# A change to a kernel

A Trainium2 kernel in Tile. Each change is traced through the code before it is run; then its result is given, and at the end why.

## The reference

~~~python
import jax, jax.numpy as jnp
from jax import lax
import numpy as np
D_MODEL = 1024
BATCH = 1
SEQ = 1024
DEPTH = 2
N_MIXERS = 2
N_ATTN_LAYERS = (DEPTH + 1) // 2
N_HGRN_LAYERS = DEPTH // 2
ATTN_HEAD_DIM = 64
ATTN_HEADS = D_MODEL // ATTN_HEAD_DIM
DILATED_PATTERNS = ((128, 1), (512, 4), (2048, 16))
N_GROUPS = len(DILATED_PATTERNS)
ROPE_THETA = 10000.0
HGRN_EXPAND = 128
HGRN_HEADS = D_MODEL // HGRN_EXPAND
HGRN_DK = HGRN_EXPAND
HGRN_DV = D_MODEL // HGRN_HEADS
HGRN_CHUNK = 64
D_FF = 4 * D_MODEL
LN_EPS = 1e-5
RMS_EPS = 1e-6
DEEPNORM_ALPHA = (2 * DEPTH) ** 0.25
DEEPNORM_BETA = (8 * DEPTH) ** -0.25
kernel_name = 'hybrid_dilated_attn_hgrn2_deepnorm'
F32 = jnp.float32
def layer_norm(x, g, b):
    xf = x.astype(F32)
    mu = jnp.mean(xf, axis=-1, keepdims=True)
    var = jnp.mean(jnp.square(xf - mu), axis=-1, keepdims=True)
    return ((xf - mu) * lax.rsqrt(var + LN_EPS) * g.astype(F32) + b.astype(F32)).astype(x.dtype)
def rotary(x, pos):
    e = x.shape[-1]
    half = e // 2
    inv = ROPE_THETA ** (-jnp.arange(half, dtype=F32) * (2.0 / e))
    ang = pos.astype(F32)[:, None] * inv[None, :]
    cos = jnp.cos(ang)[None, :, None, :]
    sin = jnp.sin(ang)[None, :, None, :]
    xf = x.astype(F32)
    x1, x2 = xf[..., :half], xf[..., half:]
    return jnp.concatenate([x1 * cos - x2 * sin, x2 * cos + x1 * sin], axis=-1).astype(x.dtype)
def dilated_window_attention(q, k, v, window, dilation):
    B, S, H, E = q.shape
    blk = window // dilation
    span = dilation * blk
    s_pad = -(-S // span) * span
    n = s_pad // dilation
    nb = n // blk
    pad = ((0, 0), (0, s_pad - S), (0, 0), (0, 0))
    def to_blocks(t):
        t = jnp.pad(t, pad).reshape(B, n, dilation, H, E).transpose(0, 2, 1, 3, 4)
        return t.reshape(B * dilation, nb, blk, H, E)
    def with_prev(t):
        prev = jnp.pad(t, ((0, 0), (1, 0), (0, 0), (0, 0), (0, 0)))[:, :-1]
        return jnp.concatenate([prev, t], axis=2)
    qb, kb, vb = to_blocks(q), to_blocks(k), to_blocks(v)
    kk, vv = with_prev(kb), with_prev(vb)
    s = jnp.einsum('znqhe,znkhe->znhqk', qb, kk).astype(F32) * (E ** -0.5)
    qi = jnp.arange(blk)[:, None]
    kj = jnp.arange(2 * blk)[None, :]
    dist = qi + blk - kj
    in_band = (dist >= 0) & (dist <= blk)
    kabs = jnp.arange(nb)[:, None, None] * blk + kj[None] - blk
    valid = in_band[None] & (kabs >= 0)
    s = jnp.where(valid[None, :, None], s, -jnp.inf)
    m = jnp.max(s, axis=-1, keepdims=True)
    p = jnp.exp(s - m)
    l = jnp.sum(p, axis=-1, keepdims=True)
    o = jnp.einsum('znhqk,znkhe->znqhe', (p / l).astype(v.dtype), vv)
    lse = (m + jnp.log(l))[..., 0].transpose(0, 1, 3, 2)
    def from_blocks(t):
        t = t.reshape(B, dilation, n, *t.shape[3:]).swapaxes(1, 2)
        return t.reshape(B, s_pad, *t.shape[3:])[:, :S]
    return from_blocks(o), from_blocks(lse)
def dilated_attention_mixer(x, w_in, w_out):
    B, S, _ = x.shape
    proj = (x @ w_in).reshape(B, S, N_GROUPS, 3, ATTN_HEADS, ATTN_HEAD_DIM)
    pos = jnp.arange(S)
    outs, lses = [], []
    for g, (window, dilation) in enumerate(DILATED_PATTERNS):
        q = rotary(proj[:, :, g, 0], pos)
        k = rotary(proj[:, :, g, 1], pos)
        o, lse = dilated_window_attention(q, k, proj[:, :, g, 2], window, dilation)
        outs.append(o)
        lses.append(lse)
    wts = jax.nn.softmax(jnp.stack(lses, axis=0), axis=0)
    o = jnp.einsum('gbsh,gbshe->bshe', wts, jnp.stack(outs, axis=0).astype(F32))
    return o.reshape(B, S, ATTN_HEADS * ATTN_HEAD_DIM).astype(x.dtype) @ w_out
def forget_lower_bounds(lb_logits):
    c = jnp.cumsum(jax.nn.softmax(lb_logits.astype(F32), axis=0), axis=0)
    return c - c[0]
def hgrn2_mixer(x, w_in, w_out, norm_g, lb):
    B, S, _ = x.shape
    H, K, V, C = HGRN_HEADS, HGRN_DK, HGRN_DV, HGRN_CHUNK
    nc = S // C
    q_raw, f_raw, i_raw = jnp.split(x @ w_in, [H * K, 2 * H * K], axis=-1)
    z = f_raw.astype(F32)
    log_f = jnp.logaddexp(jnp.log(lb), jnp.log1p(-lb) + jax.nn.log_sigmoid(z))
    key = (1.0 - lb) * jax.nn.sigmoid(-z)
    q = jax.nn.silu(q_raw.astype(F32))
    v = i_raw.astype(F32)
    def chunks(t, d):
        return t.reshape(B, nc, C, H, d).transpose(0, 3, 1, 2, 4)
    q, key, log_f, v = chunks(q, K), chunks(key, K), chunks(log_f, K), chunks(v, V)
    b = jnp.cumsum(log_f, axis=3)
    q_dec = q * jnp.exp(b)
    k_dec = key * jnp.exp(-b)
    causal = jnp.tril(jnp.ones((C, C), dtype=bool))
    a = jnp.where(causal, jnp.einsum('bhcid,bhcjd->bhcij', q_dec, k_dec), 0.0)
    o_intra = jnp.einsum('bhcij,bhcje->bhcie', a, v)
    b_last = b[:, :, :, -1:, :]
    kv = jnp.einsum('bhcjd,bhcje->bhcde', key * jnp.exp(b_last - b), v)
    chunk_decay = jnp.exp(b_last[:, :, :, 0, :])
    def step(state, inp):
        dec, kv_c = inp
        return dec[..., None] * state + kv_c, state
    s0 = jnp.zeros((B, H, K, V), F32)
    _, states = lax.scan(step, s0, (jnp.moveaxis(chunk_decay, 2, 0), jnp.moveaxis(kv, 2, 0)))
    o_inter = jnp.einsum('bhcid,cbhde->bhcie', q_dec, states)
    o = (o_intra + o_inter).transpose(0, 2, 3, 1, 4).reshape(B, S, H, V)
    o = o * lax.rsqrt(jnp.mean(o * o, axis=-1, keepdims=True) + RMS_EPS) * norm_g.astype(F32).reshape(H, V)
    return o.reshape(B, S, H * V).astype(x.dtype) @ w_out
def squared_relu_mlp(x, w_up, w_down):
    return jnp.square(jax.nn.relu(x @ w_up)) @ w_down
def setup_inputs(seed: int = 0) -> dict:
    key = jax.random.key(seed)
    ks = jax.random.split(key, 13)
    d_attn_in = N_GROUPS * 3 * ATTN_HEADS * ATTN_HEAD_DIM
    d_attn_out = ATTN_HEADS * ATTN_HEAD_DIM
    d_hgrn_in = 2 * HGRN_HEADS * HGRN_DK + HGRN_HEADS * HGRN_DV
    d_hgrn_out = HGRN_HEADS * HGRN_DV
    nrm = lambda k, shape, scale: jax.random.normal(k, shape, F32) * scale
    return {
        'x': nrm(ks[0], (BATCH, SEQ, D_MODEL), 1.0),
        'attn_w_in': nrm(ks[1], (N_ATTN_LAYERS, D_MODEL, d_attn_in), D_MODEL ** -0.5),
        'attn_w_out': nrm(ks[2], (N_ATTN_LAYERS, d_attn_out, D_MODEL), d_attn_out ** -0.5 * DEEPNORM_BETA),
        'hgrn_w_in': nrm(ks[3], (N_HGRN_LAYERS, D_MODEL, d_hgrn_in), D_MODEL ** -0.5),
        'hgrn_w_out': nrm(ks[4], (N_HGRN_LAYERS, d_hgrn_out, D_MODEL), d_hgrn_out ** -0.5 * DEEPNORM_BETA),
        'hgrn_norm_g': 1.0 + nrm(ks[5], (N_HGRN_LAYERS, d_hgrn_out), 0.02),
        'lb_logits': nrm(ks[6], (DEPTH, HGRN_HEADS * HGRN_DK), 0.1),
        'ln_mix_g': 1.0 + nrm(ks[7], (DEPTH, D_MODEL), 0.02),
        'ln_mix_b': nrm(ks[8], (DEPTH, D_MODEL), 0.02),
        'ln_ffn_g': 1.0 + nrm(ks[9], (DEPTH, D_MODEL), 0.02),
        'ln_ffn_b': nrm(ks[10], (DEPTH, D_MODEL), 0.02),
        'ffn_w_up': nrm(ks[11], (DEPTH, D_MODEL, D_FF), D_MODEL ** -0.5),
        'ffn_w_down': nrm(ks[12], (DEPTH, D_FF, D_MODEL), D_FF ** -0.5 * DEEPNORM_BETA),
    }
def reference(x, attn_w_in, attn_w_out, hgrn_w_in, hgrn_w_out, hgrn_norm_g, lb_logits,
              ln_mix_g, ln_mix_b, ln_ffn_g, ln_ffn_b, ffn_w_up, ffn_w_down):
    lbs = forget_lower_bounds(lb_logits)
    for i in range(DEPTH):
        j = i // N_MIXERS
        if i % N_MIXERS == 0:
            y = dilated_attention_mixer(x, attn_w_in[j], attn_w_out[j])
        else:
            y = hgrn2_mixer(x, hgrn_w_in[j], hgrn_w_out[j], hgrn_norm_g[j], lbs[i])
        x = layer_norm(DEEPNORM_ALPHA * x + y, ln_mix_g[i], ln_mix_b[i])
        y = squared_relu_mlp(x, ffn_w_up[i], ffn_w_down[i])
        x = layer_norm(DEEPNORM_ALPHA * x + y, ln_ffn_g[i], ln_ffn_b[i])
    return x
_drawn_inputs = setup_inputs
def setup_inputs(seed=0):
    import zlib
    import numpy as np
    out = dict(_drawn_inputs(seed))
    spreads = {}
    factors = {'hgrn_norm_g': 60.239, 'lb_logits': 8.0}
    for name, (base, spread) in spreads.items():
        noise = np.random.default_rng([zlib.crc32(name.encode()), seed]).standard_normal(out[name].shape)
        drawn = base * np.exp(spread * noise) if base else spread * noise
        out[name] = __import__('jax').numpy.asarray(drawn.astype(out[name].dtype))
    for name, factor in factors.items():
        out[name] = (out[name] * factor).astype(out[name].dtype)
    return out
~~~

## The kernel

This version passes the check below. Parts that the changes do not touch are left out, as marked.

~~~python
import math
from contextlib import ExitStack
import concourse.bass as bass
import concourse.tile as tile
from concourse import mybir
from concourse.masks import make_identity
from concourse._compat import with_exitstack
F32 = mybir.dt.float32
F32R = mybir.dt.float32r
U8 = mybir.dt.uint8
AF = mybir.ActivationFunctionType
ALU = mybir.AluOpType
AX = mybir.AxisListType
P = 128
D = 1024
S = 1024
NK = D // P
HD = 64
NPAIR = 8
DIL = (1, 4, 16)
GORD = (2, 1, 0)
NG = 3
FF = 4096
NFF = FF // P
ALPHA = 4 ** 0.25
LN_EPS = 1e-5
RMS_EPS = 1e-6
CH = 64
# ... lines 29 to 35 stand in the diff
EARLY = (2, 0)
NAHEAD = 8
NSTAY = 4
LATE = (2, 2, 2, 1)
LOADUP = 6
SPLITUP = 3
SPLITAH = 5
HOLD = 5
LOADDN = 8
SPLITDN = 2
SPLIT3 = 4
SHIFT = 4
AHEADDN = 4
LOADW = 8
# ... lines 50 to 58 stand in the diff
VISITS = {(2, 1): ((3, 8), (11, 14), (15, 18)), (0, 2): ((3, 6), (8, 11), (13, 18)),
          (1, 0): ((3, 6), (8, 11), (12, 15), (17, 20))}
VISITS_END = {(2, 1): ((3, 7), (10, 13), (14, 17)), (0, 2): ((5, 8), (9, 12), (13, 18)),
              (1, 0): ((6, 9), (11, 14), (15, 17), (18, 20))}
ROPE = {(2, 1): (((-5, -3, -2, -1), (4, 7, 7, 8)), ((-2, 0, 1, 2), (5, 8, 9, 9))),
        (0, 2): (((-5, -3, -2, -1), (4, 7, 8, 8)), ((-2, 0, 1, 2), (5, 10, 11, 11))),
        (1, 0): (((-5, -3, -2, -1), (4, 8, 8, 8)), ((-2, 0, 1, 2), (5, 10, 11, 11)))}
ROPE_END = {(0, 2): (((-3, -1, 0, 0), (3, 4, 5, 5)), ((-1, 1, 2, 3), (4, 7, 8, 9))),
            (1, 0): (((-4, -1, -1, -1), (2, 5, 6, 6)), ((-1, 3, 4, 4), (4, 7, 8, 9)))}
MIXING = (3, 4, 7, 8, 9, 11, 12)
MIXING_LATE = (4, 5, 11, 12, 13, 14, 15)
MIXING_HELD = (6, 7, 9, 10, 10, 12, 12)
MIXING_END = (3, 4, 5, 6, 7, 8, 9)
MIXED = (14, 17)
@with_exitstack
def trunk_kernel(
    ctx: ExitStack,
    tc: tile.TileContext,
    x: bass.AP,
    xT: bass.AP,
    w_attn: bass.AP,
    w_attn_out: bass.AP,
    w_hgrn: bass.AP,
    w_hgrn_i: bass.AP,
    w_hgrn_out: bass.AP,
    hgrn_g: bass.AP,
    lb_logits: bass.AP,
    ln_mix_g: bass.AP,
    ln_mix_b: bass.AP,
    ln_ffn_g: bass.AP,
    ln_ffn_b: bass.AP,
    w_up: bass.AP,
    w_down: bass.AP,
    cos_t: bass.AP,
    sin_t: bass.AP,
    masks: bass.AP,
    cmask: bass.AP,
    smask: bass.AP,
    out: bass.AP,
):
# ... lines 99 to 108 left out
    def bank(tag, name):
        if tag == "mm":
            tag = f"mm{mm_next[0] % 3}"
            mm_next[0] += 1
        return ps.tile([P, 512], F32, name=name, tag=tag, bufs={"s": 2, "pt": 2}.get(tag, 1))
# ... lines 114 to 168 left out
    def proj(w, xs):
        wh = w[0].rearrange("p (k c) -> p k c", c=P)
        wl = w[1].rearrange("p (k c) -> p k c", c=P)
        o = bank("mm", "pmm")
# ... lines 173 to 213 left out
    def z_tr(z, tags=("pt", "pt")):
        out_ = []
        for j in range(2):
            pt = bank(tags[j], "lnpt")
# ... lines 218 to 294 left out
    def attention(pre):
# ... lines 296 to 304 left out
        pairs = [[(block(u, 1), block(u, 0)) if kind == "qk" else (block(u + 1, 2), block(u, 2))
                  for kind, u in items] for items in groups]
        ORDERS = ((2, 1, 6, 7, 4, 5, 3), (3, 5, 1, 6, 7, 4, 2))
        seq = [(gi, i, j) for gi in range(len(groups)) for i in ORDERS[gi % 2] for j in range(len(groups[gi]))]
        begin_of = [min(n for n, q in enumerate(seq) if q[0] == gi) for gi in range(len(groups))] + [len(seq)]
# ... lines 310 to 352 left out
        def get_T(m, n):
# ... lines 354 to 363 left out
            if i == STAYS:
                opT[m] = opT[ORDERS[0].index(STAYS)]
# ... lines 366 to 378 left out
        def load_w(n):
            if n >= len(seq):
                return
            gi, i, j = seq[n]
            if gi == 0 and i in (2, 1):
                c = R if i == 2 else L
                if i == 2:
                    raw[gi, j, 0] = U("wa")
                nc.sync.dma_start(raw[gi, j, 0][:, c], w_attn[pairs[gi][j][0]][:, c])
                return
            for half in {1: (0,), 2: (0,), 6: (0, 1), 7: (0, 1), 3: (0, 1), 5: (1,), 4: (1,)}[i]:
                if (gi, j, half) not in raw:
                    raw[gi, j, half] = U("w" + "ab"[half])
                    nc.sync.dma_start(raw[gi, j, half], w_attn[pairs[gi][j][half]])
        comb = {}
        def split_w_(n):
            if n >= len(seq):
                return
            gi, i, j = seq[n]
# ... lines 398 to 425 left out
        def back_first(n):
            return n < len(seq) and seq[n][1] == 3 and seq[n][0] % 2
        def sums_ahead(n):
            for k in (n, n + 2):
                if back_first(k):
                    gi, _, j = seq[k]
# ... lines 432 to 460 left out
        class Inner:
# ... lines 462 to 479 left out
            def qk(self, c):
                qT, kT = res[self.u, 0], res[self.u, 1]
                if self.g == 2:
                    for half, bl in enumerate(self.halves(c)):
                        sb = bank("pt" if half else "s", "s")
# ... lines 485 to 494 left out
                for half, bl in enumerate(self.halves(c)):
                    sb = [bank("pt" if half else "s", "s") for _ in range(2)]
# ... lines 497 to 533 left out
            def ptr(self, c, other=False):
                kept = None
                for k, bl in enumerate(self.banks(c)):
                    p = self.at_.pop(bl)
                    w = 512 if len(bl) > 1 or self.prev(bl[0]) else 256
                    pt = bank("pt" if k in ((1, 2) if other else (1,) if self.g == 2 else (2, 3)) else "s", "ppt")
# ... lines 540 to 550 left out
            def vtrans(self, j, where="o"):
# ... lines 552 to 554 left out
                pt = bank(where, "vpt")
# ... lines 556 to 561 left out
            def pv(self, c):
# ... lines 563 to 566 left out
                if g == 2:
                    o = [bank(tag, "o") for tag in ("o", "pt")]
# ... lines 569 to 581 left out
                for b in self.chunks[c]:
                    if b % 4 == 0:
                        o = bank("o", "o")
# ... lines 585 to 601 left out
            def stats(self):
                pt = bank("o", "mpt")
# ... lines 604 to 660 left out
        def combine_mul(pr, og):
            v = nc.vector
            halves = [slice(hb * 512, hb * 512 + 512) for hb in range(2)]
            for g in GORD:
                for c in halves:
# ... lines 666 to 668 left out
                    if g != GORD[0]:
                        v.tensor_add(og[g][:, c], og[g][:, c], og[GORD[GORD.index(g) - 1]][:, c])
                    yield
                del fs[pr, g]
            if pr < SPILL[0]:
                nc.gpsimd.dma_start(ond[0, pr], og[GORD[2]])
                oN.append(ond[0, pr])
            else:
                oN.append(og[GORD[2]])
        fs = {}
        oN = []
        fill = {}
        def at(slot, f, first=False):
            fill.setdefault(slot, []).insert(0 if first else len(fill.get(slot, [])), f)
# ... lines 683 to 689 left out
        def product(n):
            gi, i, j = seq[n]
            back = gi % 2
            begin, end = (i in (3, 5, 1, 2), i in (3, 5, 4, 2)) if back else (i in (2, 1, 5), i in (2, 4, 3))
            if begin:
                acc[j] = bank("mm", "pmm")
# ... lines 696 to 704 left out
            kind, u = groups[gi][j]
            tv = kind == "v"
# ... lines 707 to 715 left out
            ex, ey = ep.get(kx), ep.get(ky)
# ... lines 717 to 761 left out
        def m_of(n):
            return seq[n][0] * 7 + ORDERS[seq[n][0] % 2].index(seq[n][1])
# ... lines 764 to 781 left out
        pend = []
        muls = {}
        def visit_a(u, c):
            while pend:
                pend.pop(0)()
            inner[u].qk(c)
        def visit_b(u, c, halves):
# ... lines 789 to 794 left out
            if not w.hold:
                pend.append(lambda: w.pv(c))
# ... lines 797 to 804 left out
        def begin_mix(pr):
            steps = combine(pr, ml[pr])
            muls[pr] = [lambda: next(steps, None)] * NMIX
            m_ = combine_mul(pr, ogs[pr])
            muls[pr] += [lambda: next(m_, None)] * 6
            tails[pr] = lambda: next(m_, None)
        tails, visits, turning = {}, [], set()
        for gi, items in enumerate(groups):
            us = [u for kind, u in items if kind == "qk"]
# ... lines 814 to 816 left out
            kind = tuple(units[u][1] for u in us)
            todo = [(u, c) for u in us for c in range(1 if units[u][1] == 2 else 2)]
            short = us[0] >= len(units) - 6
            for (u, c), (a, b) in zip(todo, (VISITS_END if short else VISITS)[kind]):
                visits.append((base + a, base + b, u, c))
            for j, u in enumerate(us):
                for t in range(2):
                    for step, n in enumerate((ROPE_END if us[0] >= len(units) - 4 else ROPE)[kind][t][j]):
# ... lines 825 to 829 left out
        for gi, items in enumerate(groups):
            for kind, u in items:
                if kind == "v":
# ... lines 833 to 870 left out
        next(first)
        load_w(0)
        for _ in first:
            pass
        load_w(1)
        load_w(2)
        get_T(0, 0)
        for n, b in enumerate(("11", "12", "22")):
            for _ in load_x(b):
                pass
            if n == 1:
                for k in range(3, 6):
                    load_w(k)
        for n in range(6, LOADW):
            load_w(n)
# ... lines 886 to 891 left out
        for n in range(len(seq)):
            gi, i, j = seq[n]
            for k in (n + LOADW, n + LOADW + 2):
                if k == n + LOADW or back_first(k):
                    load_w(k)
# ... lines 897 to 902 left out
            if n == len(seq) - 2 * PREA - 3:
                early = pre(oN)
            if n >= len(seq) - 2 * PREA - 1:
                next(early, None)
# ... lines 907 to 914 left out
            if n in KEEP:
                keep_T(KEEP.index(n) + 2)
# ... lines 917 to 948 left out
        return oN, lists, {DVE: last_low[0]}
    class Out:
        def __init__(self, w_dram, name, mixer):
            self.w_dram, self.name, self.mixer = w_dram, name, mixer
            self.w, self.raw, self.xo = {}, {}, [None, None]
        def load_w(self, k):
            raw = U("wor")
            self.w[k] = (U("woh", F32R), U("wol", F32R), raw)
            self.split_w(k, 0)
        def pre_steps(self, oN):
            for k in range(PREA):
                self.load(k, oN, 0)
                raw = U("wor")
                self.w[k] = (None, None, raw)
                nc.sync.dma_start(raw[:, :512], self.w_dram[k][:, :512])
            def steps():
                for k in range(PREA):
                    raw = self.w[k][2]
                    hi, lo = U("woh", F32R), U("wol", F32R)
                    self.w[k] = hi, lo, raw
                    split(raw[:, :512], hi[:, :512], lo[:, :512])
                    yield
                    self.split_k(k, 0)
                    yield
            return steps()
        def split_w(self, k, dm):
            hi, lo, raw = self.w[k]
            c = slice(dm * 512, dm * 512 + 512)
            nc.sync.dma_start(raw[:, c], self.w_dram[k][:, c])
            split(raw[:, c], hi[:, c], lo[:, c])
            if dm == 1:
                self.w[k] = (hi, lo)
        def load(self, k, oN, h):
            if k >= SPILL[self.mixer]:
                self.raw[k] = oN[k]
                return
            self.raw[k] = U("onr")
            c = slice(h * 512, h * 512 + 512)
            nc.sync.dma_start(self.raw[k][:, c], oN[k][:, c])
        def split_k(self, k, h):
# ... lines 989 to 1000 stand in the diff
        xo = pr.xo
        name = pr.name
        split_k = pr.split_k
        for k in range(NK):
            a[k] = (lambda t, k=k: xo[t // 4].h(k, slice((t % 4) * P, (t % 4) * P + P)),
                    lambda t, k=k: xo[t // 4].l(k, slice((t % 4) * P, (t % 4) * P + P)))
        nka = NKA[pr.mixer]
        def operands():
            for k in range((PREA, NPRE)[pr.mixer], nka):
                pr.load(k, oN, 0)
                pr.load_w(k)
                split_k(k, 0)
            for k in range(nka):
                pr.split_w(k, 1)
        (behind(operands, low) if low else operands)()
        z = []
        def load_z(t):
            while len(z) <= min(t, 7):
                zt = U("z")
                nc.sync.dma_start(zt, resid(len(z)))
                z.append(zt)
        load_z(2)
        parts = {}
        total = max(len(fill), 1)
        count = [0, 0]
        ticks = 3 * nka + 5 * 7
        def tick():
            count[0] += 1
            while fill and count[1] * ticks < count[0] * total:
                for f in fill.pop(0):
                    f()
                count[1] += 1
        def stage_a(tiles, ks):
            os = [bank("mm", "pmm") for _ in tiles]
            for k in ks:
                for (t, dm), o in zip(tiles, os):
# ... lines 1037 to 1043 left out
        def second(n):
            for _ in range(n):
                if ahead and len(oN) > ahead[0]:
                    k = ahead.pop(0)
                    pr.load(k, oN, 1)
                    split_k(k, 1)
        ks = list(range(nka))
        stage_a([(0, 0), (1, 0), (2, 0)], ks)
        for n, (t, dm) in enumerate([(0, 1), (1, 1), (2, 1), (3, 0), (3, 1)]):
            load_z(max(t, 1) + 1)
            if n in (1, 3) and len(w) < NK:
                k = len(w)
                pr.load_w(k)
                pr.split_w(k, 1)
            k = len(ks)
            if k < 7 and len(oN) > k and k < len(w):
                pr.raw[k] = oN[k]
                split_k(k, 0)
# ... lines 1062 to 1065 left out
        while len(w) < NK:
            k = len(w)
            pr.load_w(k)
# ... lines 1069 to 1072 left out
        for k in range(len(ks), NK):
            pr.raw[k] = oN[k]
            split_k(k, 0)
# ... lines 1076 to 1081 left out
        def fin(t, dms=(0, 1)):
            load_z(t)
            for dm in dms:
                o = bank("mm", "pmm")
                c = slice(dm * 512, dm * 512 + 512)
                old = parts.get((t, dm), [])
# ... lines 1088 to 1114 left out
    def ffn(li, xf, late, res, gB_ap, bB_ap, last, pre=None, mid=None, side=None):
# ... lines 1116 to 1121 left out
        seq = [(p, i) for p in range(NAHEAD) for i in (1, 2)]
        seq += [(p, i) for p in range(NAHEAD) for i in (6, 5, 7, 4, 3)]
        seq += [(p, i) for p in range(NAHEAD, NP) for i in (1, 6, 2, 7, 5, 4, 3)]
        raw, comb, H = {}, {}, {}
        st = [{} for _ in range(NP)]
        def key(p, half, i):
            return p, half, p < NAHEAD and i < 3
        def load_up(n):
            if n >= len(seq):
                return
            p, i = seq[n]
            if i == 6 and NSTAY <= p < NAHEAD:
# ... lines 1134 to 1141 left out
        def split_up(n):
            if n >= len(seq):
                return
            p, i = seq[n]
# ... lines 1146 to 1177 left out
        def acc(p, i):
            n = "A" if i < 3 else "B" if i in (6, 7) else "D" if i == 4 else "C"
            if n not in st[p]:
                even = ("mm", "mm", "mm")
                odd = ("s", "s", "o")
                tags = odd if p % 2 else even
                st[p][n] = bank("mm" if p < NAHEAD and n == "A" else tags["ABCD".index(n) % 3], "pup")
            return st[p][n]
        def store(p, n, ap):
            nc.sync.dma_start(hd[SRC.index(n), p], ap)
# ... lines 1188 to 1192 left out
        def product_up(n):
            p, i = seq[n]
# ... lines 1195 to 1202 left out
            if i == 1:
                act(p1, o, AF.Copy)
                if NSTAY <= p < NAHEAD:
# ... lines 1206 to 1214 left out
            elif i == 7:
                u3, c22 = pair_tile(p, "c")
                v.tensor_add(u3, o, p1)
                if p < NAHEAD:
                    v.tensor_add(c22, st[p]["C"], u3)
                    square(p, "A22", c22)
            elif i == 5 and p >= NAHEAD:
# ... lines 1222 to 1323 left out
        def product_down(n):
            i, j, qs = steps[n]
            sh, sl, T_ = ops[n]
            if j == 0 and i in (1, 5):
                cur["x"] = [bank(t, "pdx") for t in ("mm", "mm", "mm", "o")]
            if j == 0 and i in (6, 2):
                cur["y"] = [bank(t, "pdy") for t in ("s", "s", "pt", "pt")]
# ... lines 1331 to 1361 left out
        def after(n):
            i, j, qs = steps[n]
            x_, y_ = cur.get("x"), cur.get("y")
# ... lines 1365 to 1371 left out
            if j == NP - 1:
# ... lines 1373 to 1407 left out
                        todo.extend([None, lambda: tr(6), None, lambda: norm_of(0), None, None, None,
                                     lambda: tr(7), None, lambda: norm_of(1), None, None, None])
                elif qs == PASS[1]:
                    plus(qs[0], R, x_[qs[0]])
                    todo.extend([None, lambda: norm_of(2)])
                    if pre:
                        todo.append(pre)
                else:
                    plus(qs[0], R, x_[qs[0]])
                    while todo:
                        f = todo.pop(0)
                        if f:
                            f()
                    norm_of(qs[0])
            elif todo:
                f = todo.pop(0)
                if f:
                    f()
        credit = [0.0]
        def beside(rate):
            credit[0] += rate if side else 0
            while credit[0] >= 1:
                credit[0] -= 1
                next(side, None)
        for n in range(LOADUP):
            load_up(n)
        for n in range(SPLITAH):
            split_up(n)
        done = SPLITAH
        low_up()
        order = in_order((mybir.EngineType.PE, mybir.EngineType.DVE, mybir.EngineType.SP, ))
        for n in range(len(seq)):
            if n == 2 * NAHEAD:
                order.__enter__()
            load_up(n + LOADUP)
            if n + AHEADDN >= len(seq):
                split_down(n + AHEADDN - len(seq))
# ... lines 1445 to 1451 stand in the diff
            while done < (n + SPLITAH if n + SPLITAH < 2 * NAHEAD else max(n + SPLITUP, 2 * NAHEAD - 1)) + 1:
                split_up(done)
                done += 1
            if n + LOADDN >= len(seq):
                load_down(n + LOADDN - len(seq))
        low_up()
        order.__exit__()
        order = in_order((mybir.EngineType.DVE,))
        order.__enter__()
        for n in range(len(steps)):
            if n == NP:
                order.__exit__()
            if mid and n >= 3 * NP:
                next(mid, None)
            load_down(n + LOADDN)
            product_down(n)
            split_down(n + SPLITDN)
            sum_up(1)
            beside(SIDE_DOWN.get(steps[n][0], 0))
            if n + SPLIT3 < len(steps) and len(steps[n + SPLIT3][2]) == 1:
                split_down(n + SPLITDN + 1)
                split_down(n + SPLIT3)
            after(n)
        return xn, [lambda t=t: tr(t) for t in range(4)]
    def hgrn_consts(hc):
        lg = cp.tile([P, 2, 8], F32, name="lg")
        before = [i.name for i in nc.cur_bb.bb.instructions if i.engine == mybir.EngineType.SP][-1]
        nc.sync.dma_start(lg, lb_logits)
        tc.add_manual_dep(list(nc.cur_bb.bb.instructions)[-1], before, mybir.DependencyInfo(
            mybir.DependencyClass.NoSync, mybir.DependencyReason.DATA), reason="behind")
        cc = {}
        def c8(name):
            cc[name] = cp.tile([P, 8], F32, name="hc_" + name)
            return cc[name]
        v = nc.vector
        mx = c8("mx")
        v.tensor_tensor(mx, lg[:, 0], lg[:, 1], op=ALU.max)
# ... lines 1489 to 1511 left out
            return t
        def cut(t, src, name):
            m = c8(name)
            v.tensor_scalar(m, src, 0.0, None, op0=ALU.is_gt)
            v.tensor_mul(t, t, m)
            yield
            v.tensor_scalar(m, m, -1.0, 1e30, op0=ALU.add, op1=ALU.mult)
            v.tensor_add(t, t, m)
        lbm = c8("lbm")
        v.tensor_scalar(lbm, lb, 1e-18, None, op0=ALU.max)
        yield
        C = safe_ln(oml, "C")
        yield
        dd = c8("dd")
        v.tensor_scalar(dd, oml, -1.0, 1.0, op0=ALU.mult, op1=ALU.add)
        iz = c8("iz")
        v.tensor_scalar(iz, dd, 0.0, None, op0=ALU.is_equal)
        v.tensor_scalar(dd, dd, 1e-30, None, op0=ALU.max)
        yield
        v.reciprocal(dd, dd)
        v.tensor_mul(dd, dd, lb)
        yield
        v.tensor_mul(C, C, dd)
        v.tensor_mul(iz, iz, lb)
        v.tensor_sub(C, C, iz)
        yield
        yield from cut(C, oml, "Cm")
        yield
        g = cp.tile([P, 8], F32, name="hg")
        nc.sync.dma_start(g, hgrn_g)
        cm = cp.tile([P, 512], U8, name="cm")
        cmf = wp.tile([P, 512], F32, name="cmf", tag="p")
        nc.sync.dma_start(cmf, cmask)
        v.tensor_copy(cm, cmf)
        hc.extend((lbm, C, g, cm))
    class Gates:
        FORM = {5: 0, 6: 1, 7: 2, 3: 3}
# ... lines 1549 to 1556 stand in the diff
                    self.seq.append(("g", h + 2, 2))
                self.seq.append(("g", h, 4))
            self.raw, self.H = {}, {}
            self.side = self.sums()
        def sums(self):
            L, R = slice(0, 512), slice(512, 1024)
            v = nc.vector
            todo = [("g", 0)] + [("v", k) for k in range(4)] + [("g", h) for h in range(1, 8)]
            def load(kind, k):
                a, b = U("pa"), U("pb")
                if kind == "g":
                    nc.sync.dma_start(a, w_hgrn[8 + k])
                    nc.sync.dma_start(b, w_hgrn[k])
                    return a[:, L], a[:, R], b[:, L], b[:, R]
                nc.sync.dma_start(a, w_hgrn_i[k])
                nc.sync.dma_start(b, w_hgrn_i[k + 4])
                return a[:, L], b[:, L], a[:, R], b[:, R]
            nxt = load(*todo[0])
            yield
            stores = []
            for n, (kind, k) in enumerate(todo):
                u = k + 8 * (kind == "v")
                a11, a12, a21, a22 = nxt
                ta, tb = U("ps"), U("ps")
                sums = ta[:, L], ta[:, R], tb[:, L], tb[:, R]
                H = []
                def hi(i):
                    H.append(U("pH", F32R))
                    act(H[i][:, L], sums[i], AF.Copy)
                def lo(i):
                    v.tensor_sub(H[i][:, R], sums[i], H[i][:, L].bitcast(F32))
                    stores.append((self.d[u, i], H[i]))
                def store():
                    while stores:
                        dst, src = stores.pop(0)
                        nc.gpsimd.dma_start(dst, src.bitcast(F32))
                v.tensor_add(sums[0], a21, a22)
# ... lines 1594 to 1606 left out
                if n + 1 < len(todo):
                    nxt = load(*todo[n + 1])
# ... lines 1609 to 1620 left out
        def load(self, n):
            if n >= len(self.seq) or self.seq[n] in self.raw or self.seq[n] in self.H:
                return
            e = kind, a, b = self.seq[n]
            i, unit = (a, 8 + b) if kind == "v" else (b, a)
            if i in self.FORM:
                t = self.H[e] = U("H", F32R)
                nc.sync.dma_start(t.bitcast(F32), self.d[unit, self.FORM[i]])
                return
            t = self.raw[e] = wp.tile([P, 512], F32, name="wr", tag="p")
            c = slice(0, 512) if i == 1 or i == 2 and kind == "v" else slice(512, 1024)
            if kind == "v":
                src = w_hgrn_i[b + 4 * (i > 1)]
            else:
                src = w_hgrn[a + 8 * (i < 4)]
            nc.sync.dma_start(t, src[:, c])
        def split(self, n):
            if n >= len(self.seq) or self.seq[n] not in self.raw:
                return
            e = self.seq[n]
# ... lines 1641 to 1643 left out
        def begin(self):
            for n in range(4):
                self.load(n)
            for n in range(4):
                self.split(n)
    def hgrn(xf, late, consts, pre, gw):
# ... lines 1650 to 1660 left out
        def head_pieces(hd, kd, kd2, qd, dec, oNt):
# ... lines 1662 to 1664 left out
            def trans():
                d = U("k2n")
                for j in range(2):
                    pt = bank("pt", "hpt")
# ... lines 1669 to 1673 left out
            def amat():
                a = bank("s", "as")
# ... lines 1676 to 1680 left out
            def kv(j):
                if j == 0:
                    st["S"] = [U("stA"), U("stB")]
                kb = [bank("s" if j else "pt", "kvps") for _ in range(2)]
# ... lines 1685 to 1699 left out
            def omats():
                os = [bank("o", "ho"), bank("s", "ho")]
# ... lines 1702 to 1712 left out
                onorm(os)
                del vn[hd]
            def onorm(os):
                w = small([P, 4, 8], "rms")
                sq = wp.tile([P, 512], F32, name="sq", tag="p")
                for j, o in enumerate(os):
                    for e in range(4):
                        c = slice(e * P, (e + 1) * P)
                        act(sq[:, c], o[:, c], AF.Square, accum_out=w[:, 0, j * 4 + e:j * 4 + e + 1])
                v.tensor_scalar(w[:, 0], w[:, 0], 1.0 / P, RMS_EPS, op0=ALU.mult, op1=ALU.add)
                act(w[:, 1], w[:, 0], AF.Ln)
                act(w[:, 1], w[:, 1], AF.Exp, scale=-0.5)
                v.tensor_mul(w[:, 2], w[:, 0], w[:, 1])
                v.tensor_mul(w[:, 2], w[:, 2], w[:, 1])
                v.tensor_scalar(w[:, 2], w[:, 2], -0.5, 1.5, op0=ALU.mult, op1=ALU.add)
                v.tensor_mul(w[:, 3], w[:, 2], w[:, 1])
                for j, o in enumerate(os):
                    on = wp.tile([P, 512], F32, name="on", tag="pts")
                    v.tensor_mul(on.rearrange("p (t e) -> p t e", e=P), o.rearrange("p (t e) -> p t e", e=P),
                                 w[:, 3, j * 4:j * 4 + 4].unsqueeze(2).broadcast_to([P, 4, P]))
                    st["on", j] = on
            def otr(j):
                on = st.pop(("on", j))
                pt = bank("pt", "opt")
                for i in range(4):
                    nc.tensor.transpose(pt[:, i * P:(i + 1) * P], on[:, i * P:(i + 1) * P], ident)
                act(oNt.rearrange("p (s h j e) -> p j s h e", h=2, j=2, e=CH)[:, j],
                    pt.rearrange("p (s h e) -> p s h e", h=2, e=CH), AF.Identity, scale=gT[:, hd:hd + 1])
                if j == 1:
                    if hd < SPILL[1]:
                        nc.sync.dma_start(ond[1, hd], oNt)
                    oN.append(ond[1, hd] if hd < SPILL[1] else oNt)
            return [
                [lambda: load_values(hd), trans],
                [lambda: kv(0), lambda: kv(1)],
                [amat],
# ... lines 1749 to 1754 stand in the diff
            vn[hd] = U("vn")
            nc.sync.dma_start(vn[hd].rearrange("p (t c) -> p t c", c=P),
                              vald[:, :, hd * P:(hd + 1) * P].rearrange("t p c -> p t c"))
        part, cur = {}, {}
        def piece(n, q):
            if (n, q // 2) not in part:
                part[n, q // 2] = U("v" + n)
            return part[n, q // 2][:, (q % 2) * 512:(q % 2) * 512 + 512]
        def keep_values(t, c, src):
            nc.sync.dma_start(vald[t][:, c], src)
        def values(i, k):
            H, b = gw.H.pop(("v", i, k)), NB[i - 1]
            if k == 0 and i in (1, 5):
                cur["x"] = [bank(t, "pvx") for t in ("mm0", "mm1", "mm2", "o")]
            if k == 0 and i == 6:
                cur["y"] = [bank(t, "pvy") for t in ("s", "s", "pt", "pt")]
            o = cur["x" if i in (1, 2, 5, 3) else "y"]
            begin, end = k == 0 and i in (1, 5, 6), k == 3 and i in (2, 3, 4)
            for q in range(4):
                c = slice(q * P, (q + 1) * P)
                xh, xl = xf.h(b, k)[:, c], xf.l(b, k)[:, c]
                nc.tensor.matmul(o[q], xh, H[:, L], start=begin, stop=False, skip_group_check=True)
                nc.tensor.matmul(o[q], xh, H[:, R], start=False, stop=False, skip_group_check=True)
                nc.tensor.matmul(o[q], xl, H[:, L], start=False, stop=end, skip_group_check=True)
            if k < 3:
                return
            for q in range(4):
                if i == 1:
                    act(piece("p1", q), o[q], AF.Copy)
                elif i == 2:
                    act(piece("c11", q), o[q], AF.Copy)
                    keep_values(4 + q, L, piece("c11", q))
                elif i == 6:
                    v.tensor_add(piece("u2", q), o[q], piece("p1", q))
                elif i == 7:
                    v.tensor_add(piece("u3", q), o[q], piece("p1", q))
                elif i == 5:
                    v.tensor_add(piece("u3", q), o[q], piece("u3", q))
                    keep_values(q, R, piece("u3", q))
                elif i == 4:
                    v.tensor_add(piece("p1", q), o[q], piece("p1", q))
                    keep_values(4 + q, R, piece("p1", q))
                else:
                    v.tensor_add(piece("u2", q), o[q], piece("u2", q))
                    keep_values(q, L, piece("u2", q))
        z_, q_, gb, gc = {}, {}, {}, {}
# ... lines 1801 to 1807 stand in the diff
            elif i == 5:
                o = gc[h] = bank(f"mm{(h + 1) % 3}", "pg")
                q_[h] = U("qe")
            else:
                o = gc[h] if i == 3 else gb[h]
            H, b = gw.H.pop(("g", h, i)), NB[i - 1]
            begin, end = i in (2, 1, 5), i in (2, 3, 4)
            for k in range(4):
                wh, wl = H[:, k * P:(k + 1) * P], H[:, 512 + k * P:512 + (k + 1) * P]
                nc.tensor.matmul(o, wh, xf.h(b, k), start=begin and k == 0, stop=False, skip_group_check=True)
                nc.tensor.matmul(o, wh, xf.l(b, k), start=False, stop=False, skip_group_check=True)
                nc.tensor.matmul(o, wl, xf.h(b, k), start=False, stop=end and k == 3, skip_group_check=True)
            if i == 2:
                act(z_[h][:, R], o, AF.Copy)
            elif i == 1:
                v.tensor_add(z_[h][:, R], o, z_[h][:, R])
            elif i == 5:
                act(q_[h][:, L], o, AF.Copy)
            elif i == 6:
                act(z_[h][:, L], o, AF.Copy)
            elif i == 3:
                v.tensor_add(z_[h][:, L], o, z_[h][:, L])
            elif i == 7:
                v.tensor_add(q_[h][:, L], o, q_[h][:, L])
            else:
                act(q_[h][:, R], o, AF.Copy)
        def forget(hd):
            z = z_.pop(hd)
            a1 = U("a1")
            act(a1, z, AF.Abs)
            act(a1, a1, AF.Exp, scale=-1.0)
            act(a1, a1, AF.Ln, bias=one)
            ls = U("ls")
            v.scalar_tensor_tensor(ls, z, 0.0, a1, op0=ALU.min, op1=ALU.subtract)
            v.scalar_tensor_tensor(z, z, 0.0, a1, op0=ALU.max, op1=ALU.add)
            act(ls, ls, AF.Exp, bias=C[:, hd:hd + 1])
            act(ls, ls, AF.Ln, bias=lbm[:, hd:hd + 1])
            b = a1.rearrange("p (c i) -> p c i", i=CH)
            for c in (L, R):
                v.tensor_tensor_scan(a1[:, c], sm, ls[:, c], 0.0, op0=ALU.mult, op1=ALU.add)
            bl = b[:, :, CH - 1:CH]
            v.tensor_add(z, z, a1)
            act(ls, z, AF.Exp, bias=C[:, hd:hd + 1], scale=-1.0)
            zv = z.rearrange("p (c i) -> p c i", i=CH)
            v.tensor_tensor(zv, bl.broadcast_to([P, NCH, CH]), zv, op=ALU.subtract)
            act(z, z, AF.Exp, bias=C[:, hd:hd + 1])
            dec = small([P, NCH], "dec", 3)
            act(dec, bl.rearrange("p c i -> p (c i)"), AF.Exp)
            heads[hd] = dict(kd=ls, kd2=z, dec=dec, b=a1)
        def query(hd):
            q, e = q_.pop(hd), heads[hd]
            a3 = U("a3")
            act(a3, q, AF.Abs)
            act(a3, a3, AF.Exp, scale=-1.0)
            act(a3, a3, AF.Ln, bias=one)
            v.scalar_tensor_tensor(a3, q, 0.0, a3, op0=ALU.min, op1=ALU.subtract)
            v.tensor_add(a3, a3, e.pop("b"))
            act(a3, a3, AF.Exp)
            v.tensor_mul(q, q, a3)
            e["qd"] = q
        oN = []
        pend = []
        for n, e in enumerate(gw.seq):
            kind, a, b = e
            gw.load(n + AHEADH)
# ... lines 1873 to 1887 stand in the diff
                forget(a)
            if kind == "g" and b == 4:
                query(a)
                oNt = U("oN")
                new = head_pieces(a, heads[a]["kd"], heads[a]["kd2"], heads[a]["qd"], heads[a]["dec"], oNt)
                pend = [(pend[i] if i < len(pend) else []) + (new[i] if i < len(new) else [])
                        for i in range(max(len(pend), len(new)))]
        return oN, pend
    ond = dp.tile([2, NK, P, S], F32, name="ond")
    hds = [dp.tile([7, NFF // 2, P, 512], F32, name=f"hd{i}") for i in range(2)]
    p1d = dp.tile([2, NAHEAD, P, 512], F32, name="p1d")
    x1d = dp.tile([S, D], F32, name="x1d")
    x3d = dp.tile([S, D], F32, name="x3d")
    x5d = dp.tile([S, D], F32, name="x5d")
    pr = Out(w_attn_out, "a", 0)
    oN, fill, low = attention(pr.pre_steps)
    xf, late = outproj_ln(pr, oN, fill, lambda t: x[t * P:(t + 1) * P, :],
                          ln_mix_g[0], ln_mix_b[0], x1d, low)
    hc = []
    gw = Gates()
    xf, late = ffn(0, xf, late, x1d, ln_ffn_g[0], ln_ffn_b[0], False, gw.begin, hgrn_consts(hc), gw.side)
    pr = Out(w_hgrn_out, "h", 1)
    oN, fill = hgrn(xf, late, hc, pr.pre, gw)
    xf, late = outproj_ln(pr, oN, fill, lambda t: x3d[t * P:(t + 1) * P, :],
                          ln_mix_g[1], ln_mix_b[1], x5d)
    ffn(1, xf, late, x5d, ln_ffn_g[1], ln_ffn_b[1], True)
def _constants():
    import numpy as np
    f = np.float32
    half = HD // 2
    inv = (f(10000.0) ** (-np.arange(half, dtype=f) * f(2.0 / HD))).astype(f)
    ang = inv[:, None] * np.arange(S, dtype=f)[None, :]
    c, s = np.cos(ang).astype(f), np.sin(ang).astype(f)
    cos_t = np.concatenate([c, c, c, c], 0)
    sin_t = np.concatenate([-s, s, -s, s], 0)
    qi = np.arange(P)[:, None]
    kj = np.arange(P)[None, :]
# ... lines 1925 to 1961 left out
def kernel(**inputs):
# ... lines 1963 to 1969 left out
    args = [nc.dram_tensor(k, v.shape, _mybir.dt.from_np(v.dtype), kind="ExternalInput").ap()
            for k, v in arrays.items()]
    o = nc.dram_tensor("out_0_dram", (S, D), F32, kind="ExternalOutput").ap()
# ... lines 1973 to 1976 left out
~~~

## The check

Each version is built for the chip and then run in the instruction-level simulator with its race detector on. The run must end, and the outputs must be finite and agree with the reference within bounds. A version can fail by a data race, a semaphore race, a deadlock, NaN or inf, wrong values, a read of memory that it has not written, or a refusal by the build. The simulator fills memory that was never written with NaN and refuses most reads of bytes that still belong to an earlier tile. Tile gives a tile its slot at its first write; tiles of one tag take their slots in the order in which the code first writes them, while other ready work may be reordered; a deadlock over slots is found when the kernel is built.

## Change 1, to the kernel above

~~~diff
--- before.py
+++ after.py
@@ -29,7 +29,7 @@
 CL = 64
 NCH = S // CH
 NSLOT = 49
-NPRE = 2
+NPRE = 3
 PREA = 3
 SPILL = (6, 5)
 NKA = (6, 6)
@@ -50,9 +50,10 @@
 SPLITW = 5
 KEEP = (7, 9, 12, 16, 19)
 REREAD = {32: 2}
+PREH = (5, 3, 4)
 AHEADH = 4
 SPLITH = 2
-SIDE_UP = (0.25, 0.96)
+SIDE_UP = {(0, 5): 2, (1, 2): 2, (1, 7): 1, (1, 5): 2, (2, 2): 2, (2, 7): 1, (2, 5): 2}
 SIDE_DOWN = {5: 0.9, 4: 0.25, 2: 0.25}
 STAYS = 1
 NMIX = 7
@@ -989,12 +990,10 @@
             if self.xo[h] is None:
                 self.xo[h] = new_xT(h, self.name + "o")
             split(self.raw[k][:, h * 512:(h + 1) * 512], self.xo[h].h(k), self.xo[h].l(k))
-        def pre(self, oN):
-            for k in range(NPRE):
-                self.load(k, oN, 0)
-                self.load_w(k)
-            for k in range(NPRE):
-                self.split_k(k, 0)
+        def pre(self, oN, k):
+            self.load(k, oN, 0)
+            self.load_w(k)
+            self.split_k(k, 0)
     def outproj_ln(pr, oN, fill, resid, gB_ap, bB_ap, keep, low=None):
         a = {}
         w = pr.w
@@ -1445,7 +1444,7 @@
             product_up(n)
             low_up()
             sum_up(1)
-            beside(SIDE_UP[n // 56] if n >= 2 * NAHEAD and n < len(seq) - 6 else 0)
+            beside(SIDE_UP.get(((n - 2 * NAHEAD) // 40, seq[n][1]), 0) if 2 * NAHEAD + 10 <= n < len(seq) - 4 else 0)
             f = late.pop(0) if late else None
             if f:
                 f()
@@ -1549,8 +1548,9 @@
         def __init__(self):
             self.d = dp.tile([12, 4, P, 1024], F32, name="gwd")
             v = [[("v", i, k) for k in range(4)] for i in (1, 2, 6, 7, 5, 4, 3)]
-            self.seq = v[0] + v[1] + [("g", h, i) for h, i in ((0, 2), (0, 1), (1, 2), (2, 2), (0, 5), (0, 6), (0, 3), (0, 7))]
-            self.seq += v[2][:1] + [("g", 0, 4)] + v[2][1:] + v[3] + v[4] + v[5] + v[6]
+            self.seq = v[0] + [("g", 0, 2), ("g", 1, 2)] + v[1]
+            self.seq += [("g", h, i) for h, i in ((0, 1), (2, 2), (0, 5), (0, 6), (0, 3), (0, 7))]
+            self.seq += v[2] + [("g", 0, 4)] + v[3] + v[4] + v[5] + v[6]
             for h in range(1, 8):
                 self.seq += [("g", h, i) for i in (1, 5, 6, 3, 7)]
                 if h + 2 < 8:
@@ -1749,6 +1749,7 @@
                 [],
                 [omats],
                 [],
+                [],
                 [lambda: otr(0), lambda: otr(1)],
             ]
         def load_values(hd):
@@ -1801,7 +1802,7 @@
         heads = {}
         def gate(h, i):
             if i == 2:
-                o = bank(f"mm{(2, 1, 2)[h] if h < 3 else h % 3}", "pg")
+                o = bank("s" if h < 2 else f"mm{h % 3}", "pg")
                 z_[h] = U("ze")
             elif i == 1:
                 o = gb[h] = bank(f"mm{h % 3}", "pg")
@@ -1873,15 +1874,15 @@
             gw.split(n + SPLITH)
             if kind == "v":
                 values(a, b)
-                if a > 2:
-                    next(gw.side, None)
             else:
-                if e == ("g", 7, 4):
-                    pre(oN)
+                if a == 7 and b in PREH:
+                    pre(oN, PREH.index(b))
                 gate(a, b)
+            if n > 15:
+                next(gw.side, None)
             if late and n % 2 == 0:
                 late.pop(0)()
-            if kind == "g" and a > 0 and n > 40 and pend:
+            if kind == "g" and a > 0 and n > 38 and pend:
                 for f in pend.pop(0):
                     f()
             if kind == "g" and b == 3:
~~~

### Trace

1. The hunks, in order:
 - `NPRE` goes 2→3: it sets the start of `operands` for mixer 1.
 - `PREH = (5, 3, 4)` is new. `SIDE_UP` becomes a dict keyed by (block of 40, product).
 - `Out.pre` handles one k per call: U tiles onr, wor, woh, wol and `xo[0]`.
 - `beside` in the up loop uses the dict, on 26 ≤ n < 108.
 - `Gates.seq` puts ("g",0,2) and ("g",1,2) between v[0] and v[1], and ("g",0,4) after all of v[2].
 - `head_pieces` gains one empty stage before `otr`.
 - `gate` with i == 2 and h < 2 takes PSUM tag "s" instead of mm.
 - The hgrn loop calls `pre` at three gates of head 7, advances `gw.side` at each n > 15, and starts popping `pend` at n > 38.

2. `pre` and its indices. Head 7's gates run 1, 5, 6, 3, 7, 4. `PREH.index(b)` gives 5→0, 3→1, 4→2, so k = 0, 1, 2 in rising order. `operands` then covers `range(3, 6)`, and w has keys 0..5 with none missing or doubled. Raw and hi/lo for each k are created in `load_w` before `split_w(k, 1)`. The hgrn parameter `pre` is `pr.pre`, which accepts (oN, k). Attention uses `pre_steps` only.

3. Sequence positions. v[0] is 0-3, g02 is 4, g12 is 5, v[1] is 6-9, then g01 10, g22 11, g05 12, g06 13, g03 14, g07 15, v[2] 16-19, g04 20, the remaining v 21-36. Head 1 is 37-43, head 2 44-50, head 3 51-57, head 4 58-64, head 5 65-71, head 6 72-77, head 7 78-83. No entry is lost or doubled, and g05 stays at 12.

4. Does `oN[k]` exist when `pre` reads it? Stages are 0 load/trans, 1 kv, 2 amat, 3 empty, 4 omats, 5 and 6 empty, 7 otr. Pops start at 39: head 0 runs stage 0 at 39, kv at 40, omats at 43. Head 1 is then merged, and otr of head 0 falls at 46. Head 1's otr is at 51, head 2's at 58, head 3's at 65, head 4's at 72. `pre` runs at 79, 81 and 83, so `oN[0..2]` and their `ond` stores come earlier. This closes.

5. Does `operands` find `oN[5]`? Head 5 runs stages 0-5 at 72-77, stage 6 at 78, otr at 79. At return oN has six entries, exactly `nka = 6`. Head 6 runs stages 0-5 at 78-83. `fill` then has 8 lists: otr of head 6 in list 1, otr of head 7 in list 7. With total 8 and ticks 53, list 7 pops once 7·53 = 371 < 8c, so c ≥ 47. One tick per product per k would give 18 + 6 + 4·7 = 52; the tick placement and the final flush are in lines left out. This fits without leaning on the flush.

6. Does starting at n = 39 read values too early? `load_values(0)` reads `vald`; the last `keep_values` is at v[6], k = 3, n = 36. Tile tracks the DRAM tile. It closes.

7. PSUM for the moved gates. v[0] takes x = mm0, mm1, mm2, o, and `values(2, …)` continues those accumulations through n = 9. A gate at n = 4 on mm2 would wait for a bank whose release comes later. The new line gives "s", which has two slots. Gate(0,2) writes one with start at k == 0, is copied to `z_`, and ends; gate(1,2) takes the other. The next "s" user printed in this loop is v[2] at 16, which follows. mm0 is next taken by g01 at 10, mm2 by g22 at 11, mm1 by g05 at 12, all after n = 9. `gb[0]` on mm0 is last used by g04 at 20, before v[4] takes mm0 at 25; v[2] and v[3] use s/pt only. No cycle over banks.

8. Could the matmuls of g02 at n = 4 clear bits of v's open group? The Trainium skill's PSUM page says the first-matmul flag clears the whole bank on the quadrants written. The gates lie in other banks, so the x groups keep their bits.

9. Are the tokens read at n = 4, 5 already transposed? `late` holds tr(0)..tr(3), popped at n = 0, 2, 4, 6. Product 2 of a gate fills `z_[h][:, R]`, tokens 512-1023, so it needs the half of tiles 4-7. v[0] at n = 0 feeds `keep_values(4 + q, L…)`, the same tokens, so that half exists. The first gates needing others are g05 and later, at unchanged index 12.

10. Are the sums in `gwd` stored before their load? Before: n = 16..55 gives 10 and 56..105 gives 48, 58 in all. After: block 0 has product 5 for p = 2..7, 12; block 1 has products 2, 7, 5 six times each, 12 + 6 + 12 = 30; block 2 has offsets 44, 45, 46, 51, giving 2 + 1 + 2 + 2 = 7. Total 49, nine fewer. Let X be the unchanged down-phase credit. The earlier version ran at most 78 + X steps in all and passes, so the generator needs no more.

11. New count against need: the four v units (five of twelve) load from n = 12 with 49 + X, need about 5/12·(78 + X) = 33 + 0.42X. g1 is loaded at 34 with 67 + X, need 39 + 0.5X. g2 at 41 with 74 + X, need 46 + 0.58X. g7 at 75 with 108 + X against 78 + X. Every load follows its store in code, the yields being roughly even per unit; their exact places are left out. An exhausted generator is harmless through `next(…, None)`.

12. Slots of U. Side buffers may persist to n = 15 + 29 = 44 at worst, beside head 0's tiles. `pre` adds three sets, but by 79 the blocks of products 1 and 2 are finished with, and by 81 those of 5 and 6, while H tiles only shrink. The definition of U and the xT layout are left out, so the total cannot be formed; this stays a residual risk of a slot deadlock.

13. Small tags. `dec` has three slots; head h is written at its gate 3 and read by kv at the next head's second gate, so in code order one is live at a time. The "on" pair now waits three stages (omats 76, otr 79 for head 5), and the next omats comes at 82, so two tiles suffice as before. The weight loads at indices 0-11 are still all raw, twelve in number, so tag "p" sees the same run.

14. Weighing: the riskiest access is the load of `gwd` sums under the reduced side rate, closed by step 11's counts; the moved gate's bank is closed by `bank("s" if h < 2 …)`. What stays open is slot pressure that no printed line settles. The forecast is that the version runs and agrees.

Verdict before the run: it passes the check (chance of passing: 77 in 100).

### Result

The version passed the check. It also gave the right result on a Trainium2 chip.

## Why change 1 passed

A near version produced NaN or inf:

~~~text
NonfiniteError: gwd_10587 has 131072 nan elements, 100%
~~~

From that version to this one:

~~~diff
--- before.py
+++ after.py
@@ -1875,10 +1875,10 @@
             if kind == "v":
                 values(a, b)
-                if a > 2:
-                    next(gw.side, None)
             else:
                 if a == 7 and b in PREH:
                     pre(oN, PREH.index(b))
                 gate(a, b)
+            if n > 15:
+                next(gw.side, None)
             if late and n % 2 == 0:
                 late.pop(0)()
~~~

The easiest place to break was the supply of `gwd`: `Gates.sums` writes the slots only as `gw.side` is advanced, and `Gates.load` reads them by code position. This change cuts the up phase of `ffn` from 58 advances to 49. With X for the unchanged down phase, the earlier kernel made at most 78 + X.

The near version advances only in the `values` branch under `if a > 2:`. That is 20 advances, n = 16 to 36 without 20, so 69 + X in all and none after n = 36. The generator stops before its last unit is stored, yet the later heads' loads still run. The message fits: 131072 elements is 128 × 1024, one whole `gwd` slot, 100% NaN. The message names no unit; a late head, likely 7, since "g" 7 is last in `todo`.

Here `if n > 15:` followed by `next(gw.side, None)` runs for n = 16 to 83, giving 68 advances. Before the load for ("g", 7, 5) at n = 75 there are 59, so 108 + X.

The deciding rule comes from the code and message: every store must be issued before its load, and the simulator fills unwritten memory with NaN. Tile can order a load only behind a store already traced.

The trace in hindsight. The forecast was right. Steps 10 and 11 decided it: 12 + 30 + 7 = 49 against 10 + 48 = 58, then 67, 74 and 108 (each plus X) before the loads for heads 1, 2 and 7, all recounted the same. One detail is false and harmless: step 13 has kv read `dec` at the next head's second gate, but head 0's kv runs at n = 40, head 1's fourth gate, as step 4's count gives; the pop there comes before `forget(1)`, so three slots still suffice. Step 11's even spread of yields is a guess, since parts of `sums` are left out; step 9 rests on the left-out `NB`; step 5 on unseen tick calls; step 12 on the unseen slot function `U`. The pass settles step 12's doubt about a slot deadlock and shows that no load read an unwritten slot, though not that the yields are even; the chip run gave the right result as well.

To carry over. When a change slows a generator that writes a DRAM scratch tile beside other work, count its advances up to each load of that tile, the last unit above all, because an exhausted schedule of `next` calls leaves slots unwritten without any error at build.
